# A change to a kernel

A Trainium2 kernel in raw Bass. Each change is traced through the code before it is run; then its result is given, and at the end why.

## The inputs

From the reference program:

~~~python
D_MODEL = 1024
BATCH = 1
SEQ = 256
DEPTH = 2
N_META = 16
LRU_WIDTH = D_MODEL
LRU_HEADS = 4
LRU_BLOCK = LRU_WIDTH // LRU_HEADS
LRU_C = 8.0
CONV_WIDTH = 4
GDN_HEADS = 8
GDN_HEAD_DIM = 128
GDN_WIDTH = GDN_HEADS * GDN_HEAD_DIM
GDN_CHUNK = 64
AB_SPLITS = (LRU_WIDTH, 2 * LRU_WIDTH, 2 * LRU_WIDTH + 3 * GDN_WIDTH,
             2 * LRU_WIDTH + 4 * GDN_WIDTH, 2 * LRU_WIDTH + 4 * GDN_WIDTH + GDN_HEADS)
AB_IN_COLS = 2 * LRU_WIDTH + 4 * GDN_WIDTH + 2 * GDN_HEADS
AB_MIX_WIDTH = LRU_WIDTH + GDN_WIDTH
S5_GROUP = 16
S5_STATE = 64
S5_GROUPS = D_MODEL // S5_GROUP
N_EXPERTS = 64
TOP_K = 8
N_GROUPS = 8
TOPK_GROUPS = 4
EXPERT_FF = 256
SHARED_FF = 256
ROUTED_SCALE = 2.5
ALPHA = (2.0 * DEPTH) ** 0.25
BETA = (8.0 * DEPTH) ** -0.25
N_EVEN = (DEPTH + 1) // 2
N_ODD = DEPTH // 2
LN_EPS = 1e-5
NORM_EPS = 1e-6
kernel_name = 'hybrid_rglru_gdn_s5_moe_deepnorm'
~~~

The reference program's inputs, by name, type and shape:

~~~text
x: float32 [1, 256, 1024]
meta_tokens: float32 [16, 1024]
ab_w_in: float32 [1, 1024, 6160]
ab_conv_w: float32 [1, 4, 1024]
ab_conv_b: float32 [1, 1024]
lru_w_r: float32 [1, 4, 256, 256]
lru_b_r: float32 [1, 1024]
lru_w_i: float32 [1, 4, 256, 256]
lru_b_i: float32 [1, 1024]
lru_lambda: float32 [1, 1024]
gdn_conv_w: float32 [1, 4, 3072]
gdn_a_log: float32 [1, 8]
gdn_dt_bias: float32 [1, 8]
gdn_norm_w: float32 [1, 128]
ab_w_out: float32 [1, 2048, 1024]
s5_lambda_re: float32 [1, 64, 64]
s5_lambda_im: float32 [1, 64, 64]
s5_log_dt: float32 [1, 64]
s5_b_re: float32 [1, 64, 64, 16]
s5_b_im: float32 [1, 64, 64, 16]
s5_c_re: float32 [1, 64, 16, 64]
s5_c_im: float32 [1, 64, 16, 64]
s5_d: float32 [1, 1024]
s5_w_out: float32 [1, 1024, 2048]
moe_w_router: float32 [2, 1024, 64]
moe_router_bias: float32 [2, 64]
moe_w_gate: float32 [2, 64, 1024, 256]
moe_w_up: float32 [2, 64, 1024, 256]
moe_w_down: float32 [2, 64, 256, 1024]
moe_shared_w_gate: float32 [2, 1024, 256]
moe_shared_w_up: float32 [2, 1024, 256]
moe_shared_w_down: float32 [2, 256, 1024]
ln_mix_g: float32 [2, 1024]
ln_mix_b: float32 [2, 1024]
ln_ffn_g: float32 [2, 1024]
ln_ffn_b: float32 [2, 1024]
~~~

## The kernel

This version passes the check below. Parts that the changes do not touch are left out, as marked.

~~~python
import math
from contextlib import ExitStack
import numpy as np
import concourse.bass as bass
from concourse import mybir
ALU = mybir.AluOpType
ACT = mybir.ActivationFunctionType
AX_X = mybir.AxisListType.X
F32 = mybir.dt.float32
I32 = mybir.dt.int32
U32 = mybir.dt.uint32
P = 128
# ... lines 13 to 15 left out
T = META + SEQ
# ... lines 17 to 21 left out
HEADS = 8
# ... lines 23 to 25 left out
IN_ORDER = ([m for i in range(DC) for m in (i, 24 + i)] + [m for i in range(DC) for m in (8 + i, 40 + i)]
            + [m for i in range(DC) for m in (16 + i, 32 + i)])
CHUNKS = ((0, META), (META, P), (META + P, P))
LEVELS = 6
HALF = P // 2
# ... lines 31 to 36 left out
E = 64
# ... lines 38 to 40 left out
AHEAD = 3
# ... lines 42 to 44 left out
SLOTS = 64
# ... lines 46 to 50 left out
WIDTHS = (2, 2) + 4 * (4, 2, 2, 2, 2) + (2, 2, 2, 2, 4)
STARTS = [sum(WIDTHS[:i]) for i in range(len(WIDTHS))]
UNITS = [range(j, j + n) for j, n in zip(STARTS, WIDTHS)]
PAIR_RANKS = sum(n for n in WIDTHS if n == 2)
# ... lines 55 to 97 left out
        self.eng, self.sem, self.n = eng, sem, 0
# ... lines 99 to 102 left out
class Signals:
    def __init__(self, nc, numbers, prefix="", at_end=False):
        self.nc, self.numbers, self.prefix, self.held, self.at_end = nc, numbers, prefix, [], at_end
    def __enter__(self):
        return self
    def __call__(self, name):
        self.held.append(self.nc.alloc_semaphore(self.prefix + name, num=self.numbers[len(self.held)]))
        return self.held[-1]
    def __exit__(self, *failed):
        if not failed[0]:
            self.nc.clear_and_free_semaphores(self.held)
# ... lines 114 to 118 left out
    odd, even, both = free[:ODD_STAGE], free[ODD_STAGE:-EXCHANGE], free[-EXCHANGE:]
# ... lines 120 to 123 left out
    link(v.scalar_tensor_tensor(out=w, in0=w, scalar=2.0, in1=e, op0=ALU.mult, op1=ALU.mult))
# ... lines 125 to 130 left out
        link(v.scalar_tensor_tensor(out=out, in0=out, scalar=log1p_coef(k), in1=w2, op0=ALU.add, op1=ALU.mult))
def log1p_end(v, link, out, w):
    link(v.scalar_tensor_tensor(out=out, in0=out, scalar=1.0, in1=w, op0=ALU.add, op1=ALU.mult))
def in_projection(nc, k, ctx, mem):
# ... lines 135 to 143 left out
    with ExitStack() as inner:
        sem = inner.enter_context(Signals(nc, mem["numbers"]["odd"]))
        upper, low = mem["upper"], mem["route_consts"]
        ps, sums = mem["bank"][0:4], mem["bank"][4:6]
# ... lines 148 to 188 left out
        with nc.Block(no_gpsimd_drain=True) as block:
            @block.sync
            def _(sp):
# ... lines 192 to 214 left out
                for n in range(SLOTS_IN, N):
# ... lines 216 to 221 left out
                    if n == 32:
                        sp.wait_ge(kept, 16)
                        for i in range(8):
                            src = k["s5_cf_dram"].rearrange("b a x (g s) -> b g (a x) s", g=2)[i // 2, i % 2]
                            sp.dma_start(smem["s5_wide"][16 * i:16 * i + 16].rearrange("p a x s -> p (a x) s"),
                                         src.unsqueeze(0).broadcast_to([16, DC * 2 * STEP, STATES])).then_inc(spread, 16)
# ... lines 228 to 230 left out
            def _(pe):
# ... lines 232 to 236 left out
                for n in range(N):
# ... lines 238 to 263 left out
                    if n % 2 == 1 and 3 <= n < 35:
# ... lines 265 to 268 left out
                        pe.matmul(sums[i % 2][:, 0:T], ones[:], sq[:, i % 2, :], start=True, stop=True).then_inc(summed, 1)
# ... lines 270 to 283 left out
            def _(act):
# ... lines 285 to 287 left out
                step = Chain(act, act_step)
# ... lines 289 to 292 left out
                for n in range(N + 2):
                    if n == 4:
                        act.wait_ge(proj_done, 5)
                        act.copy(bd[:], ps[0][0:BD_ROWS, 0:T]).then_inc(evacuated, 1)
                    if n < N:
                        m, src = IN_ORDER[n], ps[place(n) % 4][:, 0:T]
# ... lines 299 to 307 left out
                        elif m < 32:
                            act.activation(y[:, m - 24 + DC, :], src, ACT.Silu).then_inc(evacuated, 1)
                        else:
                            act.copy(y[:, m - 40, :], src).then_inc(evacuated, 1)
# ... lines 312 to 335 left out
                    if n - 1 in spread_at:
                        h = spread_at.index(n - 1)
                        act.wait_ge(s_bc, 2 * h + 1)
                        act.copy(gb[:, h, :], row_ps[h % 2][0][:, 0:T]).then_inc(s_gb, 1)
# ... lines 340 to 366 left out
            def _(dve):
                step = Chain(dve, conv_step)
# ... lines 369 to 396 left out
                for cs, n in enumerate(conv_at):
                    m = IN_ORDER[n]
                    dve.wait_ge(started, cs + 1)
                    src, dst = ps[place(n) % 4], qkv[:, m, :] if m < 24 else xa[:, m - 32, :]
# ... lines 401 to 422 left out
def group_mixers(nc, k, ctx, mem):
    qkv, xa, y, ring = mem["qkv"], mem["xa"], mem["y"], mem["dense"]
    ident, ident2, offmask, causal = mem["ident"], mem["ident2"], mem["offmask"], mem["causal"]
    keys, queries, values = qkv[:, 0:8, :], qkv[:, 8:16, :], qkv[:, 16:24, :]
    gb, kb = mem["gb"], mem["kb_o"]
    JOIN, AHEAD = LEVELS, 6
    SETS = [(1, 0, 4), (1, 4, 4), (2, 0, 4), (2, 4, 4), (0, 0, 8)]
    with ExitStack() as inner:
        sem = inner.enter_context(Signals(nc, mem["numbers"]["even"]))
        sb = lambda name, shape: inner.enter_context(nc.sbuf_tensor(name, shape, F32))
        bank = mem["bank"]
# ... lines 434 to 438 left out
        LT = view(mem["route_consts"], 0, 5, 4, P)
        X = view(upper, GATE_UP_5 - DC * P, 4, 4, HALF)
# ... lines 441 to 453 left out
        S = flat_values[:, 0:HEADS * P].rearrange("p (h d) -> p h d", h=HEADS)
# ... lines 455 to 479 left out
        masked = [w for w in work if w[0] < LEVELS]
# ... lines 481 to 490 left out
        with nc.Block(no_gpsimd_drain=True) as block:
            @block.sync
            def _(sp):
# ... lines 494 to 504 left out
                for name in EXPERT_CONSTS:
                    sp.dma_start(mem[name][:], k[name]).then_inc(mem["expert_consts"], 16)
# ... lines 507 to 516 left out
            def _(pe):
# ... lines 518 to 534 left out
                for i in range(12):
                    cc, q, half = i // 4, i // 2 % 2, i % 2
                    t0, n = CHUNKS[cc]
                    if i >= 4:
                        pe.wait_ge(s_tok, i - 3)
                    for h in range(4):
                        src = (keys, values)[q]
                        mm = pe.transpose(bank[i % 4][0:n, h * P:(h + 1) * P], src[:, 4 * half + h, t0:t0 + n], ident[:])
                    mm.then_inc(s_tt, 1)
                for s, (cc, h0, nh) in enumerate(SETS):
                    t0, n = CHUNKS[cc]
# ... lines 546 to 605 left out
                def solve_rhs(i):
                    cc, half = rec[i]
                    t0, n = CHUNKS[cc]
# ... lines 609 to 615 left out
                def new_values(i):
                    cc, half = rec[i]
                    t0, n = CHUNKS[cc]
# ... lines 619 to 630 left out
                def outputs(i):
                    cc, half = rec[i]
                    t0, n = CHUNKS[cc]
# ... lines 634 to 660 left out
                def turn(i):
# ... lines 662 to 668 left out
                    for h in range(4):
                        mm = pe.transpose(bank[turned_bank(i)][:, h * n:(h + 1) * n], o_rows[0:n, half, h * P:(h + 1) * P],
                                          ident[0:n, 0:n])
# ... lines 672 to 735 left out
            def _(act):
# ... lines 737 to 744 left out
                for s, (cc, h0, nh) in enumerate(SETS):
# ... lines 746 to 758 left out
                def values_in(i):
# ... lines 760 to 765 left out
                    act.copy(vn[0:n, half, :], bank[value_bank(i)][0:n, :]).then_inc(s_vnc, 1)
# ... lines 767 to 777 left out
                for i, (lv, s) in enumerate(work):
# ... lines 779 to 787 left out
                    act.copy(T1[rows, i % 2, cols], bank[i % 2][rows, cols]).then_inc(s_t1c, 1)
# ... lines 789 to 805 left out
            def _(pool):
# ... lines 807 to 811 left out
                for s, (cc, h0, nh) in enumerate(SETS):
# ... lines 813 to 817 left out
                for mi, (lv, s) in enumerate(masked):
# ... lines 819 to 821 left out
                    else:
                        i = place[masked[mi - AHEAD]]
                        pool.wait_ge(s_t1, i + 1)
                        if masked[mi - AHEAD][0] == 0:
                            pool.wait_ge(s_x2, 2 * (i + 1))
                    rows = slice(0, P) if s < 4 else slice(0, META)
                    src = near[:, s] if s < 4 else LT[rows, 4].rearrange("p a b -> p (a b)")[:, 0:nh * w].rearrange(
                        "p (h t) -> p h t", h=nh)
                    o = LTo[rows, mi % AHEAD, 0:nh * w].rearrange("p (h t) -> p h t", h=nh)
                    pool.tensor_tensor(o, src, offmask[rows, lv, 0:w].unsqueeze(1).broadcast_to([rows.stop, nh, w]),
# ... lines 832 to 836 left out
            def _(dve):
                step = Chain(dve, dve_step)
                link = step.done
# ... lines 840 to 842 left out
                for q, dst in enumerate((colg, colb)):
                    src = bank[q][:, 0:3 * HEADS].rearrange("p (c h) -> p c h", c=3)
                    link(dve.tensor_copy(dst[0:META, 0, :], src[0:META, 0, :]))
                    dve.tensor_copy(dst[:, 1:3, :], src[:, 1:3, :]).then_inc(s_colc, 1)
                    dve.wait_ge(s_colc, q + 1)
                for cc, (t0, n) in enumerate(CHUNKS):
                    link(dve.tensor_copy(egl[:, cc, :], gb[:, :, t0 + n - 1]))
                link(dve.tensor_copy(nbeg[:], colg[:]))
                dve.tensor_tensor(kd[:], egl[:], colg[:], ALU.subtract).then_inc(s_kdx, 1)
                for s, (cc, h0, nh) in enumerate(SETS):
                    t0, n = CHUNKS[cc]
                    d = LT[0:n, s].rearrange("p a b -> p (a b)")[:, 0:nh * n].rearrange("p (h t) -> p h t", h=nh)
                    link(dve.tensor_tensor(d, gb[0:n, h0:h0 + nh, t0:t0 + n],
# ... lines 856 to 863 left out
                for i in range(12):
                    cc, q, half = i // 4, i // 2 % 2, i % 2
                    t0, n = CHUNKS[cc]
# ... lines 867 to 873 left out
                for s, (cc, h0, nh) in enumerate(SETS):
# ... lines 875 to 906 left out
                def state_in(i):
# ... lines 908 to 910 left out
                    src = bank[6 + half][:].rearrange("p (h d) -> p h d", h=4)
                    if cc == 0:
                        dve.tensor_copy(sh, src).then_inc(s_sc, 1)
# ... lines 914 to 916 left out
                    dve.tensor_tensor(sh, sh, src, ALU.add).then_inc(s_sc, 1)
                for i, (lv, s) in enumerate(work):
# ... lines 919 to 921 left out
                    if lv == 0:
                        rows = slice(0, P) if s < 4 else slice(0, META)
                        idb = (ident2[:] if s < 4 else ident[rows, rows]).unsqueeze(1).broadcast_to([rows.stop, nh, w])
                        xx, yy = (X[:, s], Yn[:, s]) if s < 4 else (X0[:], Y0[:])
                        mi = masked.index(work[i])
# ... lines 927 to 976 left out
                def gate_rows(i):
                    cc, half = rec[i]
                    t0, n = CHUNKS[cc]
                    z = y[:, DC + 4 * half:DC + 4 * half + 4, t0:t0 + n]
# ... lines 981 to 983 left out
                def residual(m, q):
                    n = q * DC + m
                    dve.wait_ge(projected, n + 1)
                    src = bank[(2, 3, 0, 1)[m % (4 if q else 2)]][:, 0:T]
                    if q == 0:
                        dve.scalar_tensor_tensor(out=hT[:, m, :], in0=hT[:, m, :], scalar=ALPHA, in1=src,
                                                 op0=ALU.mult, op1=ALU.add).then_inc(added, 1)
                    else:
                        dve.tensor_tensor(hT[:, m, :], hT[:, m, :], src, ALU.add).then_inc(added, 1)
# ... lines 993 to 1042 left out
EXPERT_CONSTS = ("sort_par", "unit_first", "spread_pos", "slot_id", "tok", "pair_base")
def load_router(sp, k, mem, layer):
# ... lines 1045 to 1047 left out
    sp.dma_start(mem["after"][:], k["after"]).then_inc(loaded, 16)
def load_shared_gate_up(sp, k, mem, layer):
    w_gu, _ = shared_weights(mem)
    for q, name in enumerate(("sh_gate", "sh_up")):
# ... lines 1052 to 1054 left out
    _, w_dn = shared_weights(mem)
# ... lines 1056 to 1064 left out
def load_first_experts(sp, k, mem, layer, js=range(FIXED)):
# ... lines 1066 to 1069 left out
def layer_norm(mem, sem, sb):
    hN, acc, ones, ln, eps = mem["hT"], mem["acc"], mem["ones"], mem["ln_par"], mem["eps"]
    sums, sqs = mem["bank"][0:2]
# ... lines 1073 to 1075 left out
    def tensor(pe):
        for c in range(DC):
            pe.wait_ge(squared, c + 1)
            mm = pe.matmul(sqs[:, 0:T], ones[:], sq[:, c, :], start=(c == 0), stop=(c == DC - 1))
        mm.then_inc(sq_summed, 1)
    def scalar(act):
# ... lines 1082 to 1085 left out
        act.activation(rstd[:], sqs[:, 0:T], ACT.Ln, scale=1.0 / D, bias=eps[:, 2:3]).then_inc(logged, 1)
# ... lines 1087 to 1092 left out
    def vector(dve):
        dve.tensor_scalar(mean[:], sums[:, 0:T], 1.0 / D, None, ALU.mult).then_inc(meaned, 1)
# ... lines 1095 to 1103 left out
def expert_exchange(nc, mem, layer, held):
    W = T - first_token(layer)
    sem = held.enter_context(Signals(nc, mem["numbers"]["exchange"], f"x{layer}_", layer == DEPTH - 1))
    sb = lambda name, shape, dt=F32: held.enter_context(nc.sbuf_tensor(f"x{layer}_{name}", shape, dt))
    ex = {"xg": sb("xg", [P, 2, D]), "selw": sb("selw", [P, AHEAD, P]), "gsb": sb("gsb", [P, 2, W]), "hit": sb("hit", [P, W]),
          "sg": sb("sg", [P, 4, W]), "idf": sb("idf", [P, 1]), "idx": sb("idx", [P, 4, 1], I32)}
    for name in ("xg_zero", "going", "unit_selected", "rows_broadcast", "gates_in", "scatter_ready", "index_summed",
                 "index_ready"):
        ex[name] = sem(name)
# ... lines 1113 to 1119 left out
def shared_half(pe, mem, ex, hN, bank, j, cs=range(DC)):
    q, m = divmod(j, FC)
    W, w_gu = hN.shape[-1], shared_weights(mem)[0]
    for c in cs:
        mm = pe.matmul(bank[:, 0:W], w_gu[:, c, q * FF + m * P:q * FF + (m + 1) * P], hN[:, c, :],
                       start=(c == 0), stop=(c == DC - 1))
# ... lines 1126 to 1130 left out
def shared_gate(dve, mem, ex, banks, m, W):
    dve.wait_ge(ex["sh_act"], m + 1)
    dve.wait_ge(ex["sh_gu"], FC + m + 1)
    held = mem["shared_act"][:, m, 0:W]
    dve.tensor_tensor(held, held, banks[FC + m][:, 0:W], ALU.mult).then_inc(ex["sh_mul"], 1)
def is_wide(i):
    return int(len(UNITS[i]) == 4)
def select_unit(dve, mem, ex, i, shift):
    dve.tensor_scalar(ex["selw"][:, i % AHEAD, :], mem["spread_pos"][:, is_wide(i), :], shift, None,
                      ALU.is_equal).then_inc(ex["unit_selected"], 1)
def spread_unit(pe, mem, ex, i, banks, W):
    pe.wait_ge(ex["unit_selected"], i + 1)
    selw, pg = ex["selw"][:, i % AHEAD, :], mem["pg"]
    pe.matmul(banks[0][:, 0:W], selw[0:E], pg[0:E, 0:W], start=True, stop=True)
    pe.matmul(banks[1][:, 0:W], selw[E:], pg[E:, 0:W], start=True, stop=True).then_inc(ex["rows_broadcast"], 1)
def gates_in(act, ex, i, banks, W):
    act.wait_ge(ex["rows_broadcast"], i + 1)
    if i >= 2:
        act.wait_ge(ex["scatter_ready"], i - 1)
    act.copy(ex["gsb"][:, i % 2], banks[1][:, 0:W]).then_inc(ex["gates_in"], 1)
def place_unit(dve, mem, ex, i, banks, W):
    scatter_unit(dve, mem, ex, i, banks, W)
    locate_unit(dve, mem, ex, i, banks, W)
def scatter_unit(dve, mem, ex, i, banks, W):
    dve.wait_ge(ex["gates_in"], i + 1)
    mine = mem["slot_id"][:, is_wide(i):is_wide(i) + 1]
    dve.scalar_tensor_tensor(out=ex["sg"][:, i % 4, :], in0=banks[0][:, 0:W], scalar=mine, in1=ex["gsb"][:, i % 2],
                             op0=ALU.is_equal, op1=ALU.mult).then_inc(ex["scatter_ready"], 1)
def locate_unit(dve, mem, ex, i, banks, W):
    dve.wait_ge(ex["rows_broadcast"], i + 1)
    mine = mem["slot_id"][:, is_wide(i):is_wide(i) + 1]
    if i > 0:
        dve.wait_ge(ex["index_ready"], i)
    dve.scalar_tensor_tensor(out=ex["hit"][:], in0=banks[0][:, 0:W], scalar=mine, in1=mem["tok"][:, 0:W],
                             op0=ALU.is_equal, op1=ALU.mult, accum_out=ex["idf"][:]).then_inc(ex["index_summed"], 1)
    dve.wait_ge(ex["index_summed"], i + 1)
    if i >= 4:
        dve.wait_ge(ex["gathered"][i % 2], 16 * ((i - 4) // 2 + 1))
    dve.tensor_scalar_add(ex["idx"][:, i % 4, :], ex["idf"][:], OUTSIDE).then_inc(ex["index_ready"], 1)
# ... lines 1170 to 1175 left out
        bounds_check=T - 1, oob_is_err=False).then_inc(ex["gathered"][i % 2], 16)
def norm_and_route(nc, k, mem, layer, ex):
    first, tiles = first_token(layer), token_tiles(layer)
    W, NT = T - first, len(tiles)
    hN, ident, pg, ones, ln, eps = mem["hT"][:, :, first:], mem["ident"], mem["pg"], mem["ones"], mem["ln_par"], mem["eps"]
    with ExitStack() as inner:
# ... lines 1182 to 1188 stand in the diff
        key_ps, sort_ps = bank[5], bank[3]
        sq, mean, rstd = mem["acc"][:, :, 0:W], sb("mean", [P, W]), sb("rstd", [P, W])
        rows = rows_of(mem["acc"], 2)
        tail = sb("rows_tail", [META, D]) if NT > 2 else None
        row_tile = lambda tt: rows[:, tt, :] if tt < 2 else tail[:]
        wr, rb, after = (mem[n] for n in ("router_w", "router_b", "after"))
        wg = sb("wg", [P, DC, E]) if layer == DEPTH - 1 else view(mem["gate_up_5"], 0, DC, E)
        lgT = sb("logits", [E, W]) if layer == DEPTH - 1 else mem["gate_up_5"][0:E, DC * E:DC * E + W]
        bias = sb("logit_bias", [E, 1])
        bi, mb, mr = (sb(n, [P, NT, E]) for n in ("bi", "mb", "mr"))
        sg2 = sb("sel_gates", [P, NT, 2, E])
        sel, gt = sg2[:, :, 0, :], sg2[:, :, 1, :]
# ... lines 1201 to 1207 stand in the diff
        sort = mem["sort_par"]
        key_off, number, ranks, twice, extras = (sort[:, a:b] for a, b in (
            (0, 1), (1, 2), (2, 2 + E), (2 + E, 2 + E + P), (2 + E + P, 2 + 2 * E + P)))
        ahead, warm = halves_ahead(layer), sb("warm", [1, 1])
        loaded, gu_ready = mem["router_loaded"], mem["shared_gate_up_ready"]
        meaned, centred, squared, sq_summed, sd_ready, rooted, scaled, out = (sem(n) for n in (
            "meaned", "centred", "squared", "sq_summed", "deviation", "rooted", "scaled", "normed"))
# ... lines 1215 to 1222 stand in the diff
        gain = lambda c: ln[:, 4 * layer * DC + c:4 * layer * DC + c + 1]
        shift = lambda c: ln[:, (4 * layer + 1) * DC + c:(4 * layer + 1) * DC + c + 1]
        with nc.Block(no_gpsimd_drain=True) as block:
            @block.sync
            def _(sp):
                if layer > 0:
# ... lines 1229 to 1234 left out
            def _(pool):
# ... lines 1236 to 1239 left out
                for tt, (t0, n) in enumerate(tiles):
                    pool.wait_ge(rows_c, NT + tt + 1)
                    pool.dma_start(mem["rows_dram"][t0:t0 + n, :], row_tile(tt)[0:n]).then_inc(stored, 16)
# ... lines 1243 to 1248 left out
            def _(pe):
                pe.wait_ge(loaded, 48 * (layer + 1))
                for c in range(DC):
                    mm = pe.matmul(bias_ps[0:E, 0:1], wr[:, c, :], shift(c), start=(c == 0), stop=(c == DC - 1))
                mm.then_inc(biased, 1)
                for c in range(DC):
                    pe.wait_ge(squared, c + 1)
                    mm = pe.matmul(sqs[:, 0:W], ones[:], sq[:, c, :], start=(c == 0), stop=(c == DC - 1))
                mm.then_inc(sq_summed, 1)
                pe.wait_ge(weighed, 1)
                for c in range(DC):
                    pe.matmul(lg_ps[0:E, 0:W], wg[:, c, :], hN[:, c, :], start=(c == 0), stop=(c == DC - 1)).then_inc(logits, 1)
                pe.wait_ge(scored, 1)
                for tt, (t0, n) in enumerate(tiles):
                    mm = pe.transpose(sc_ps[0:n, tt * E:(tt + 1) * E], lgT[:, t0:t0 + n], ident[0:E, 0:E])
                mm.then_inc(score_turned, 1)
                def turn_rows(i):
                    half, tt = divmod(i, NT)
                    t0, n = tiles[tt]
# ... lines 1268 to 1270 left out
                    elif i >= 4:
                        pe.wait_ge(rows_c, i - 3)
                    for c in range(4):
                        mm = pe.transpose(row_ps[i][0:n, c * P:(c + 1) * P], hN[:, 4 * half + c, t0:t0 + n], ident[:])
                    mm.then_inc(rows_t, 1)
                for i in range(2 * NT):
# ... lines 1277 to 1302 stand in the diff
            @block.scalar
            def _(act):
                def normal(c):
                    act.wait_ge(scaled, c + 1)
                    act.activation(hN[:, c, :], hN[:, c, :], ACT.Identity, scale=gain(c), bias=shift(c)).then_inc(out, 1)
                for c in range(DC):
                    act.wait_ge(centred, c + 1)
                    act.activation(sq[:, c, :], hN[:, c, :], ACT.Square).then_inc(squared, 1)
                act.wait_ge(sq_summed, 1)
                act.activation(rstd[:], sqs[:, 0:W], ACT.Sqrt, scale=1.0 / D, bias=eps[:, 2:3]).then_inc(sd_ready, 1)
# ... lines 1313 to 1317 left out
                act.activation(lgT[:], lgT[:], ACT.Sigmoid, bias=bias[:, 0:1]).then_inc(scored, 1)
                for c in range(3, DC):
                    normal(c)
                for i in range(2 * NT):
                    half, tt = divmod(i, NT)
                    n = tiles[tt][1]
                    act.wait_ge(rows_t, i + 1)
# ... lines 1325 to 1335 stand in the diff
            def _(dve):
                step = Chain(dve, step_s)
                link = step.done
                dve.tensor_scalar(mean[:], sums[:, 0:W], 1.0 / D, None, ALU.mult).then_inc(meaned, 1)
                dve.wait_ge(meaned, 1)
                for c in range(DC):
                    dve.tensor_tensor(hN[:, c, :], hN[:, c, :], mean[:], ALU.subtract).then_inc(centred, 1)
# ... lines 1343 to 1348 stand in the diff
                dve.reciprocal(rstd[:], rstd[:]).then_inc(rooted, 1)
                dve.wait_ge(rooted, 1)
                for c in range(0, 4):
                    scale(c)
                dve.wait_ge(logits, DC)
                dve.tensor_tensor(lgT[:], lg_ps[0:E, 0:W], rstd[0:E], ALU.mult).then_inc(logit_in, 1)
                for c in range(4, DC):
                    scale(c)
                dve.wait_ge(score_turned, 1)
                sc = sc_ps[:, 0:NT * E].rearrange("p (t e) -> p t e", t=NT)
                link(dve.tensor_tensor(bi[:], sc, rb[:].unsqueeze(1).broadcast_to([P, NT, E]), ALU.add))
                for i in range(NT * GROUPS):
# ... lines 1361 to 1364 left out
                for tt in range(NT):
                    ins = dve.max(out=g8[:, tt, :], in_=gs[:, tt, :])
                link(ins)
                link(dve.memset(g8[:, :, TOP_GROUPS:], 3e30))
                for tt in range(NT):
                    ins = dve.match_replace(out=gm[:, tt, :], in_to_replace=g8[:, tt, :], in_values=gs[:, tt, :],
# ... lines 1371 to 1374 left out
                link(dve.scalar_tensor_tensor(out=flat(mb),
                                              in0=gm[:].rearrange("p t g -> p (t g)").unsqueeze(2).broadcast_to(
                                                  [P, NT * GROUPS, 8]),
                                              scalar=-2e30, in1=flat(bi), op0=ALU.mult, op1=ALU.add))
                for tt in range(NT):
                    ins = dve.max(out=t8[:, tt, :], in_=mb[:, tt, :])
                link(ins)
                for tt in range(NT):
                    ins = dve.match_replace(out=mr[:, tt, :], in_to_replace=t8[:, tt, :], in_values=mb[:, tt, :],
                                            imm_value=-3e30)
                link(ins)
                dve.tensor_tensor(sel, mr[:], mb[:], ALU.not_equal).then_inc(selected, 1)
# ... lines 1387 to 1417 stand in the diff
                dve.tensor_scalar(mem["unit_shift"][:], mem["unit_first"][:, 0:len(UNITS)], rank2[:, 0:1], None, ALU.add)
# ... lines 1419 to 1427 stand in the diff
    acc, ident, pg = mem["acc"], mem["ident"], mem["pg"]
    shift, xg, sg = mem["unit_shift"], ex["xg"], ex["sg"]
    gate_in, idf_ok, gathered = ex["gates_in"], ex["index_summed"], ex["gathered"]
    first, last, N = first_token(layer), layer == DEPTH - 1, len(UNITS)
    W = T - first
    PIECES = 2 * FC if last else DC
    total, out_rows = rows_of(mem["acc"], 2), rows_of(mem["hT"], 2)
    with ExitStack() as inner:
        sem = inner.enter_context(Signals(nc, mem["numbers"]["even"], f"e{layer}_", layer == DEPTH - 1))
        sb = lambda name, shape, dt=F32: inner.enter_context(nc.sbuf_tensor(f"e{layer}_{name}", shape, dt))
        bank = mem["bank"]
# ... lines 1439 to 1445 left out
        _, sh_down_w = shared_weights(mem)
# ... lines 1447 to 1456 left out
        rounds = more_rounds(k, mem, layer, sem, (addd, PIECES * N), PIECES, piece, dict(
            bank=bank, xg=xg, xgT=xgT, selw=ex["selw"], basew=ex["selw"][:, 1, :], gsb=ex["gsb"], hit=ex["hit"], sg=sg,
# ... lines 1459 to 1462 left out
        with nc.Block(no_gpsimd_drain=not last) as block:
            @block.sync
            def _(sp):
                def experts_after(i):
                    js = [j for j in LOADS[i] if j != SHARED_NEXT]
                    es = [expert_at(sp, mem, j) for j in js]
                    if js[0] in IN_HALVES:
                        for half, freed in enumerate((gu_low, gu)):
# ... lines 1471 to 1507 left out
            def _(pe):
                def broadcast(i):
# ... lines 1510 to 1512 left out
                    spread_unit(pe, mem, ex, i, spread_to(i), W)
                def turn(i):
# ... lines 1515 to 1518 left out
                    for c in range(DC):
                        mm = pe.transpose((t0b, t1b)[c // 4][:, (c % 4) * P:(c % 4 + 1) * P],
                                          xg[:, i % 2, c * P:(c + 1) * P], ident[:])
                    mm.then_inc(turned, 1)
                def gate_up(i):
                    n = P // len(UNITS[i])
                    for j in UNITS[i]:
# ... lines 1526 to 1533 left out
                    for c in range(DC):
                        for j in UNITS[i] if c == DC // 2 else ():
                            if j in IN_HALVES:
                                pe.wait_ge(gu_ready[SLOT_OF[j]], times_loaded(layer, j))
                        for e, j in enumerate(UNITS[i]):
# ... lines 1539 to 1563 left out
                def turn_act(i):
# ... lines 1565 to 1567 left out
                    for f in range(FC):
                        mm = pe.transpose(atb[:, f * P:(f + 1) * P], ac[:, f * P:(f + 1) * P], ident[:])
                    mm.then_inc(at, 1)
                def down(i):
                    n = P // len(UNITS[i])
                    for j in UNITS[i]:
# ... lines 1574 to 1580 left out
                    for h, yb in enumerate((y0b, y1b)):
                        for j in UNITS[i] if h == 1 else ():
                            if j in LAST_IN:
                                pe.wait_ge(dn_ready[SLOT_OF[j]], times_loaded(layer, j))
                        for f in range(FC):
                            for e, j in enumerate(UNITS[i]):
# ... lines 1587 to 1638 left out
            def _(act):
                def turned_in(i):
# ... lines 1641 to 1643 left out
                    act.copy(xgT[:, i % 2, 0:4, :], t0b[:].rearrange("p (c n) -> p c n", c=4)).then_inc(ev0, 1)
                turned_in(0)
                gates_in(act, ex, 2, spread_to(2), W)
                longest = rounds["longest"](act)
                for i in range(N):
# ... lines 1649 to 1659 left out
                    act.copy(aT[:], atb[:, 0:FF].rearrange("p (f n) -> p f n", f=FC)).then_inc(ate, 1)
                    if i + AHEAD < N:
                        gates_in(act, ex, i + AHEAD, spread_to(i + AHEAD), W)
# ... lines 1663 to 1665 left out
                    act.copy(ys[:, 0:BLOCK], y0b[:]).then_inc(ye0, 1)
# ... lines 1667 to 1670 left out
            def _(dve):
                def select(i):
                    dve.wait_ge(ex["rows_broadcast"], i - AHEAD + 1)
                    select_unit(dve, mem, ex, i, shift[:, i:i + 1])
# ... lines 1675 to 1714 left out
                select_unit(dve, mem, ex, 2, shift[:, 2:3])
# ... lines 1716 to 1744 left out
def final_norm(k, mem, sem, out, total, out_rows, parts, xg, xgT, addd, done):
# ... lines 1746 to 1772 left out
    def vector(dve):
# ... lines 1774 to 1782 left out
        for tile in range(2):
# ... lines 1784 to 1786 left out
            for half in range(2):
# ... lines 1788 to 1790 left out
                dve.scalar_tensor_tensor(out=by_row(out_rows[:, tile, columns]),
                                         in0=turned_columns[:, half * SLOTS:(half + 1) * SLOTS, :],
# ... lines 1793 to 1795 left out
def more_rounds(k, mem, layer, sem, main, PIECES, piece, buf):
    acc, ident, pg, base, slot_id, tok = (mem[n] for n in ("acc", "ident", "pg", "pair_base", "slot_id", "tok"))
    bank, xg, xgT, selw, basew, gsb, hit, sg, idf, idx, sl, ac, aT, ys, gu_w, dn_w = (buf[n] for n in (
        "bank", "xg", "xgT", "selw", "basew", "gsb", "hit", "sg", "idf", "idx", "sl", "ac", "aT", "ys", "gu_w", "dn_w"))
    t0b, t1b, gub, atb, y0b, y1b, c0b, c1b = bank
    W, last = T - first_token(layer), layer == DEPTH - 1
    gu_ready, dn_ready, passed = sem("round_gate_up_ready"), sem("round_down_ready"), sem("round_passed")
    round_set, picked, rows_bc, gate_in, placed, indexed, going, gathered = (sem(f"round_{n}") for n in (
        "set", "picked", "rows_broadcast", "gates_in", "placed", "indexed", "gather_going", "gathered"))
    turned, in_a, in_b, gu, silu, mul, at, ate = (sem(f"round_{n}") for n in (
        "turned", "turned_in_a", "turned_in_b", "gate_up", "silu", "gated", "act_turned", "act_in"))
    resummed = sem("round_rows_summed")
    dn, y_a, y_b, combined, added = (sem(f"round_{n}") for n in ("down", "y_in_a", "y_in_b", "combined", "added"))
    def longest(eng):
        return eng.value_load(mem["count"][0:1, 0:1], min_val=0, max_val=T + SLOTS // 2)
    def over_items(eng, longest, item, new_round=None, at_end=None):
        with eng.If(longest > SLOTS):
            eng.wait_ge(main[0], main[1])
            with eng.Fori(1, (longest + (SLOTS - 1)) // SLOTS) as r:
# ... lines 1815 to 1839 left out
    def tensor(pe, longest, summed):
        def item(p, n):
            pe.wait_ge(picked, n)
            pe.matmul(t0b[:, 0:W], selw[0:E, 0, :], pg[0:E, 0:W], start=True, stop=True)
            pe.matmul(t1b[:, 0:W], selw[E:, 0, :], pg[E:, 0:W], start=True, stop=True).then_inc(rows_bc, 1)
            pe.wait_ge(indexed, n)
            pe.wait_ge(gathered, n * 16)
            for c in range(DC):
                mm = pe.transpose((t0b, t1b)[c // 4][:, (c % 4) * P:(c % 4 + 1) * P],
                                  xg[:, 0, c * P:(c + 1) * P], ident[:])
# ... lines 1850 to 1853 left out
            for c in range(DC):
                for e in range(2):
                    half = slice(e * SLOTS, (e + 1) * SLOTS)
# ... lines 1857 to 1860 left out
            for f in range(FC):
                mm = pe.transpose(atb[:, f * P:(f + 1) * P], ac[:, f * P:(f + 1) * P], ident[:])
# ... lines 1863 to 1865 left out
            for h, yb in enumerate((y0b, y1b)):
                for f in range(FC):
                    for e in range(2):
                        half = slice(e * SLOTS, (e + 1) * SLOTS)
# ... lines 1870 to 1889 left out
    def scalar(act, longest, at_end=None):
        def item(p, n):
            act.wait_ge(rows_bc, n)
            act.copy(gsb[:, 0], t1b[:, 0:W]).then_inc(gate_in, 1)
            act.wait_ge(turned, n)
            act.copy(xgT[:, 0, 0:4, :], t0b[:].rearrange("p (c n) -> p c n", c=4)).then_inc(in_a, 1)
# ... lines 1896 to 1898 left out
            act.copy(aT[:], atb[:, 0:FF].rearrange("p (f n) -> p f n", f=FC)).then_inc(ate, 1)
            act.wait_ge(dn, n)
            act.copy(ys[:, 0:BLOCK], y0b[:]).then_inc(y_a, 1)
        over_items(act, longest, item, at_end=at_end)
    def vector(dve, longest, total, parts):
        def new_round(r):
            dve.tensor_scalar_add(pg[0:E, 0:W], pg[0:E, 0:W], -float(SLOTS)).then_inc(round_set, 1)
# ... lines 1906 to 1908 left out
        def item(p, n):
            dve.tensor_scalar(selw[:, 0, :], basew[:], 0.0, None, ALU.is_equal).then_inc(picked, 1)
            dve.wait_ge(gate_in, n)
            dve.tensor_scalar_add(basew[:], basew[:], -2.0).then_inc(placed, 1)
            dve.scalar_tensor_tensor(out=sg[:, 0, :], in0=t0b[:, 0:W], scalar=slot_id[:, 0:1], in1=gsb[:, 0],
                                     op0=ALU.is_equal, op1=ALU.mult).then_inc(placed, 1)
            dve.scalar_tensor_tensor(out=hit[:], in0=t0b[:, 0:W], scalar=slot_id[:, 0:1], in1=tok[:, 0:W],
                                     op0=ALU.is_equal, op1=ALU.mult, accum_out=idf[:]).then_inc(placed, 1)
            dve.wait_ge(placed, n * 3)
# ... lines 1918 to 1933 left out
        def sums_again():
            for m in range(PIECES):
                _, tile, _, columns = piece(m)
                dve.tensor_reduce(parts[:, m:m + 1], total[:, tile, columns], AX_X, ALU.add).then_inc(resummed, 1)
# ... lines 1938 to 1954 left out
    link(dve.scalar_tensor_tensor(out=r, in0=ku, scalar=-C1, in1=th, op0=ALU.mult, op1=ALU.add))
    link(dve.scalar_tensor_tensor(out=r, in0=ku, scalar=-C2, in1=r, op0=ALU.mult, op1=ALU.add))
    link(dve.scalar_tensor_tensor(out=r, in0=ku, scalar=-C3, in1=r, op0=ALU.mult, op1=ALU.add))
# ... lines 1958 to 2094 left out
    sb = lambda name, shape: ctx.enter_context(nc.sbuf_tensor(f"s5_{name}", shape, F32))
# ... lines 2096 to 2104 left out
def load_near(sp, k, mem):
    near = near_weights(mem)
    for i, src in enumerate((k["s5_cb_dram"], k["s5_c0"], k["s5_cw_dram"][0], k["s5_cw_dram"][1])):
        sp.dma_start(near[:, i], src).then_inc(mem["near_loaded"], 16)
# ... lines 2109 to 2122 left out
def s5_near_terms(pe, mem, late):
    s5, held = mem["s5"], near_weights(mem)
# ... lines 2125 to 2149 left out
def s5_mixer(nc, k, mem, ex, buffers):
    hT, ring = mem["hT"], mem["dense"]
    with ExitStack() as outer:
        first = first_token(DEPTH - 1)
        W, FS = T - first, first // STEP
# ... lines 2155 to 2297 left out
        with ExitStack() as inner:
            sem = glu
            mem["experts"] = ex.enter_context(nc.sbuf_tensor("experts1", [P, 4, 3 * D * FF // P], F32))
            ps, sums = mem["bank"][0:4], mem["bank"][4]
# ... lines 2302 to 2306 left out
            with nc.Block(no_gpsimd_drain=True) as block:
# ... lines 2308 to 2334 left out
                def _(act):
                    for m in range(2 * DC):
                        act.wait_ge(proj, m + 1)
                        if m < DC:
                            act.copy(val[:, m, :], product(m)).then_inc(taken, 1)
# ... lines 2340 to 2351 left out
def trunk(nc, k, out, phases=4):
    with ExitStack() as ctx:
        sb = lambda name, shape, dt=F32: ctx.enter_context(nc.sbuf_tensor(name, shape, dt))
        sem = lambda name: ctx.enter_context(nc.semaphore(name))
        mem = {
            "hT": sb("hT", [P, DC, T]), "dense": sb("dense_ring", [P, 2, DC, BLOCK]),
            "ident": sb("ident", [P, P]), "ones": sb("ones", [P, P]), "eps": sb("eps", [P, 3]),
            "ln_par": sb("ln_par", [P, 8 * DC]), "s5_d": sb("s5_d", [P, DC]),
            "s5_rho": sb("s5_rho", [P, S5_TILES]),
            "consts_loaded": sem("consts_loaded"), "rows_stored": sem("rows_stored"), "expert_consts": sem("expert_consts_loaded"),
# ... lines 2362 to 2409 left out
        ex = ctx.enter_context(ExitStack())
# ... lines 2411 to 2425 left out
def constants():
# ... lines 2427 to 2437 left out
    ex = np.arange(E)
# ... lines 2439 to 2445 left out
    return {
        "ident": np.eye(P, dtype=f), "ident2": np.tile(np.eye(HALF, dtype=f), (2, 1)), "offmask": offmask,
        "causal": (i[None, :] >= i[:, None]).astype(f), "sel8": sel8,
        "eps": np.tile(np.array([[NORM_EPS, NORM_EPS * P, LN_EPS]], f), (P, 1)),
        "after": (t[None, None, :] > tile_tok[:, :, None]).astype(f),
# ... lines 2451 to 2453 left out
        "unit_first": np.concatenate([np.tile(-first, (P, 1)), i[:, None] % E - first[None, 0:2]], axis=1).astype(f),
# ... lines 2455 to 2532 left out
~~~

## The check

Each version is built for the chip and then run in the instruction-level simulator with its race detector on. The run must end, and the outputs must be finite and agree with the reference within bounds. A version can fail by a data race, a semaphore race, a deadlock, NaN or inf, wrong values, a read of memory that it has not written, or a refusal by the build. The simulator fills memory that was never written with NaN and refuses most reads of bytes that still belong to an earlier tile. The race detector takes semaphore waits and drains, with what follows from them, as order. Queue order serves between TensorE's matmuls and transposes, except in the row-tile case below; on another engine it does not order a compute instruction's write after an earlier compute instruction's read, whatever the distance. It also counts as data races, when nothing orders them, two engines on one PSUM bank and 32-partition quadrant, reads included; two matmuls from different row tiles of one tiling mode into one bank and quadrant; and two Pool instructions in which different Q7 cores both read or both write the same 16 partitions, the cores being counted from each operand's start partition. A wait on an engine's compute instruction covers its earlier compute instructions. Most reads of SBUF or PSUM bytes last written under another tensor's name are refused, padding included.

## Change 1, to the kernel above

~~~diff
--- before.py
+++ after.py
@@ -1182,7 +1182,7 @@
         sem = inner.enter_context(Signals(nc, mem["numbers"]["odd"], f"r{layer}_"))
         sb = lambda name, shape, dt=F32: inner.enter_context(nc.sbuf_tensor(f"r{layer}_{name}", shape, dt))
         bank = mem["bank"]
-        sums, sqs, lg_ps, bias_ps, sc_ps, rank_ps, both_ps = (bank[b] for b in (4, 5, 6, 7, 0, 5, 3))
+        sums, sqs, lg_ps, bias_ps, sc_ps, place_ps, row_places_ps, both_ps = (bank[b] for b in (4, 5, 6, 7, 0, 5, 4, 3))
         row_ps = [bank[b] for b in (1, 2, 3, 7, 1, 2)]
         sh_ps = [bank[b] for b in (6, 4, 5, 3)]
         spread_ps = ((bank[1], bank[2]), (bank[7], bank[0]))
@@ -1201,7 +1201,7 @@
         m8 = sb("m8", [P, NT * GROUPS, 8])
         gs, g8, gm = (sb(n, [P, NT, GROUPS]) for n in ("gs", "g8", "gm"))
         t8, ws = sb("t8", [P, NT, 8]), sb("ws", [P, NT])
-        maskT = sb("maskT", [E, W])
+        lifted = sb("lifted", [E, W])
         cm, key, rank, extra = (sb(n, [E, 1]) for n in ("cm", "key", "rank", "extra"))
         keys, above, at_rank = (sb(n, [E, E]) for n in ("keys", "above", "at_rank"))
         row, rank2 = sb("row", [1, E]), sb("rank2", [P, 1])
@@ -1215,8 +1215,8 @@
         weighed, biased, bias_in, logits, logit_in, scored = (sem(n) for n in (
             "weights_scaled", "bias_summed", "bias_in", "logits_summed", "logits_scaled", "scored"))
         score_turned, rows_t, rows_c, stored = sem("scores_turned"), sem("rows_turned"), sem("rows_copied"), mem["rows_stored"]
-        step_s, selected, gated, ranked, masked, placed = (sem(n) for n in (
-            "step", "selected", "gated", "ranked", "mask_in", "placed"))
+        step_s, selected, gated, ranked, located, placed, gates_spread, counted = (sem(n) for n in (
+            "step", "selected", "gated", "ranked", "places_by_token", "placed", "gates_spread", "counted"))
         keyed, spread, placed_by, sorted_, maxed = (sem(n) for n in (
             "keys_ready", "keys_spread", "ranks_ready", "sorted", "count_ready"))
         warmed, ordered, asked = sem("table_held"), sem("order_ready"), sem("gather_asked")
@@ -1277,26 +1277,36 @@
                     turn_rows(i)
                 pe.wait_ge(selected, 1)
                 for tt, (t0, n) in enumerate(tiles):
-                    mm = pe.matmul(rank_ps[0:E, 0:W], sel[0:n, tt, :], after[0:n, tt, 0:W],
-                                   start=(tt == 0), stop=(tt == NT - 1))
+                    for src, (_, held) in enumerate(tiles[:tt + 1]):
+                        mm = pe.matmul(place_ps[0:n, tt * E:(tt + 1) * E], after[0:held, src, t0:t0 + n], sel[0:held, src, :],
+                                       start=(src == 0), stop=(src == tt))
+                mm.then_inc(ranked, 1)
+                pe.wait_ge(located, 1)
+                for tt, (t0, n) in enumerate(tiles):
+                    mm = pe.transpose(row_places_ps[0:E, t0:t0 + n], sel[0:n, tt, :], ident[0:n, 0:n])
                 mm.then_inc(ranked, 1)
                 pe.wait_ge(gated, 1)
                 pe.wait_ge(rows_c, 3)
                 for tt, (t0, n) in enumerate(tiles):
                     mm = pe.transpose(both_ps[:, t0:t0 + n], sg2[0:n, tt].rearrange("p q e -> p (q e)"), ident[0:n, 0:n])
                 mm.then_inc(ranked, 1)
-                pe.wait_ge(placed, 2)
-                pe.wait_ge(rows_c, 2 * NT)
-                for i in range(2):
-                    spread_unit(pe, mem, ex, i, spread_ps[i], W)
                 pe.wait_ge(mem["expert_consts"], 16 * len(EXPERT_CONSTS))
                 pe.wait_ge(keyed, 1)
                 pe.matmul(key_ps[0:E, 0:E], ones[0:E, 0:E], keys[:], start=True, stop=True).then_inc(spread, 1)
-                pe.wait_ge(masked, 1)
+                pe.wait_ge(placed, 1)
+                pe.wait_ge(rows_c, 2 * NT)
+                pe.wait_ge(ex["unit_selected"], 2)
+                for i in range(2):
+                    pe.matmul(spread_ps[i][0][:, 0:W], ex["selw"][0:E, i], pg[0:E, 0:W], start=True, stop=True).then_inc(
+                        ex["rows_broadcast"], 1)
+                pe.wait_ge(placed, 2)
                 pe.wait_ge(placed_by, 2)
                 pe.matmul(sort_ps[:, 2 * E:2 * E + 1], twice, rank[:], start=True, stop=True)
                 pe.matmul(sort_ps[0:1, 0:E], number, at_rank[:], start=True, stop=True)
                 pe.matmul(sort_ps[0:1, E:2 * E], cm[:], at_rank[:], start=True, stop=True).then_inc(sorted_, 1)
+                for i in range(2):
+                    pe.matmul(spread_ps[i][1][:, 0:W], ex["selw"][E:, i], pg[E:, 0:W], start=True, stop=True).then_inc(
+                        gates_spread, 1)
                 pe.wait_ge(gu_ready, 32 * (layer + 1))
                 for j in range(ahead):
                     shared_half(pe, mem, ex, hN, sh_ps[j], j)
@@ -1325,11 +1335,13 @@
                     src = row_ps[i][0:n, :].rearrange("p (c q r) -> p c q r", c=4, r=DC)
                     dst = row_tile(tt)[0:n].rearrange("p (r c q) -> p c q r", r=DC, c=DC)[:, 4 * half:4 * half + 4]
                     act.copy(dst, src).then_inc(rows_c, 1)
-                act.wait_ge(ranked, 2)
-                act.copy(maskT[:], both_ps[0:E, 0:W]).then_inc(masked, 1)
+                act.wait_ge(counted, 1)
+                act.copy(pg[0:E, 0:W], row_places_ps[0:E, 0:W]).then_inc(placed, 1)
+                act.wait_ge(ranked, 3)
                 act.copy(pg[E:, 0:W], both_ps[E:, 0:W]).then_inc(placed, 1)
                 for i in range(2):
-                    gates_in(act, ex, i, spread_ps[i], W)
+                    act.wait_ge(gates_spread, i + 1)
+                    act.copy(ex["gsb"][:, i], spread_ps[i][1][:, 0:W]).then_inc(ex["gates_in"], 1)
                 for m in range(min(ahead, FC)):
                     shared_silu(act, mem, ex, sh_ps, m, W)
             @block.vector
@@ -1343,6 +1355,10 @@
                 def scale(c):
                     dve.wait_ge(logits, c + 1)
                     dve.tensor_tensor(hN[:, c, :], hN[:, c, :], rstd[:], ALU.mult).then_inc(scaled, 1)
+                dve.wait_ge(mem["expert_consts"], 16 * len(EXPERT_CONSTS))
+                fixed = mem["unit_first"]
+                for i in range(2):
+                    select_unit(dve, mem, ex, i, fixed[:, len(UNITS) + i:len(UNITS) + i + 1])
                 dve.wait_ge(biased, 1)
                 dve.tensor_copy(bias[:], bias_ps[0:E, 0:1]).then_inc(bias_in, 1)
                 dve.wait_ge(sd_ready, 1)
@@ -1387,31 +1403,25 @@
                 dve.wait_ge(selected, 1)
                 link(dve.tensor_tensor(gt, sc, sel, ALU.mult))
                 link(dve.tensor_reduce(ws[:], gt, AX_X, ALU.add))
+                dve.wait_ge(ranked, 1)
+                dve.scalar_tensor_tensor(out=sel, in0=place_ps[:, 0:NT * E].rearrange("p (t e) -> p t e", t=NT), scalar=1.0,
+                                         in1=sel, op0=ALU.add, op1=ALU.mult).then_inc(located, 1)
                 link(dve.reciprocal(ws[:], ws[:]))
                 link(dve.tensor_scalar(ws[:], ws[:], SCALE, None, ALU.mult))
                 dve.tensor_tensor(gt, gt, ws[:].unsqueeze(2).broadcast_to([P, NT, E]), ALU.mult).then_inc(gated, 1)
-                dve.wait_ge(mem["expert_consts"], 16 * len(EXPERT_CONSTS))
-                fixed = mem["unit_first"]
-                for i in range(2):
-                    select_unit(dve, mem, ex, i, fixed[:, len(UNITS) + i:len(UNITS) + i + 1])
-                dve.wait_ge(masked, 1)
-                dve.scalar_tensor_tensor(out=pg[0:E, 0:W], in0=rank_ps[0:E, 0:W], scalar=1.0, in1=maskT[:],
-                                         op0=ALU.add, op1=ALU.mult).then_inc(placed, 1)
-                dve.wait_ge(placed, 2)
-                link(dve.tensor_reduce(cm[:], pg[0:E, 0:W], AX_X, ALU.max))
+                dve.wait_ge(ranked, 2)
+                dve.tensor_reduce(cm[:], row_places_ps[0:E, 0:W], AX_X, ALU.max).then_inc(counted, 1)
+                dve.wait_ge(counted, 1)
                 link(dve.scalar_tensor_tensor(out=key[:], in0=cm[:], scalar=float(E), in1=key_off, op0=ALU.mult,
                                               op1=ALU.add))
                 dve.tensor_scalar(keys[:], ident[0:E, 0:E], key[:, 0:1], None, ALU.mult).then_inc(keyed, 1)
-                locate_unit(dve, mem, ex, 0, spread_ps[0], W)
                 dve.wait_ge(spread, 1)
                 dve.scalar_tensor_tensor(out=above[:], in0=key_ps[0:E, 0:E], scalar=key[:, 0:1], in1=ones[0:E, 0:E],
                                          op0=ALU.is_gt, op1=ALU.mult, accum_out=rank[:]).then_inc(placed_by, 1)
                 dve.wait_ge(placed_by, 1)
                 dve.tensor_scalar(at_rank[:], ranks, rank[:, 0:1], None, ALU.is_equal).then_inc(placed_by, 1)
-                locate_unit(dve, mem, ex, 1, spread_ps[1], W)
                 for i in range(2):
-                    scatter_unit(dve, mem, ex, i, spread_ps[i], W)
-                link(dve.tensor_scalar(extra[:], rank[:], PAIR_RANKS - 0.5, float(SLOTS // 2), ALU.is_gt, ALU.mult))
+                    locate_unit(dve, mem, ex, i, spread_ps[i], W)
                 dve.wait_ge(sorted_, 1)
                 dve.tensor_copy(mem["order"][:], sort_ps[0:1, 0:E]).then_inc(ordered, 1)
                 link(dve.tensor_copy(rank2[:], sort_ps[:, 2 * E:2 * E + 1]))
@@ -1419,9 +1429,12 @@
                 link(dve.tensor_tensor(row[:], sort_ps[0:1, E:2 * E], extras[0:1], ALU.add))
                 link(dve.tensor_reduce(rank2[0:1], row[:], AX_X, ALU.max))
                 dve.tensor_copy(mem["count"][:], rank2[0:1]).then_inc(maxed, 1)
-                dve.wait_ge(ex["rows_broadcast"], 2)
-                link(dve.scalar_tensor_tensor(out=pg[0:E, 0:W], in0=maskT[:], scalar=extra[:, 0:1], in1=pg[0:E, 0:W],
-                                              op0=ALU.mult, op1=ALU.add))
+                dve.wait_ge(placed_by, 2)
+                link(dve.tensor_scalar(extra[:], rank[:], PAIR_RANKS - 0.5, float(SLOTS // 2), ALU.is_gt, ALU.mult))
+                link(dve.tensor_scalar(lifted[:], pg[0:E, 0:W], 0.0, extra[:, 0:1], ALU.is_gt, ALU.mult))
+                link(dve.tensor_tensor(pg[0:E, 0:W], pg[0:E, 0:W], lifted[:], ALU.add))
+                for i in range(2):
+                    scatter_unit(dve, mem, ex, i, spread_ps[i], W)
                 for m in range(ahead - FC):
                     shared_gate(dve, mem, ex, sh_ps, m, W)
 def experts(nc, k, mem, layer, ex, out=None):
~~~

### Trace

1. The hunks, in order.
- Bank names: `rank_ps` (bank 5) becomes `place_ps` (bank 5), and `row_places_ps` is added on bank 4.
- `maskT` becomes `lifted`, also [E, W].
- Semaphores: `masked` goes; `located`, `gates_spread` and `counted` come.
- PE: places are computed token-major in bank 5, then transposed to bank 4, then the `both_ps` transposes follow. The key matmul moves up, the two row spreads come next, then the sort, then the two gate spreads.
- ACT: `pg[0:E]` is copied from bank 4, `pg[E:]` from bank 3, and `gsb` after `gates_spread`.
- DVE: the first two `select_unit` calls move up. `sel` becomes places in place. `cm` is taken from bank 4, both locates follow the ranking, and the lift and scatters come last.

2. Counting matmuls. Tiles in layer 0 are two of 128 and one of 16 (`tail` is [META, D]). For tt=0 there is one matmul; for tt=1, src 0 and 1; for tt=2, src 0, 1 (K=128) and 2 (K=16), M=16. `lhsT` is `after[0:held, src, t0:t0+n]`, [held, n]; `rhs` is [held, 64]; the output is [n, 64]. Later tiles hold no earlier token, so stopping at src==tt gives the former count. Each group finishes before the next `start=True` clears the bank's bits, and the Trainium skill's PSUM page says that clears bits and not data. Columns 0:192 fit one bank. Row tiles all start at row 0, so no pair comes from different row tiles of one mode.

3. Does DVE read unwritten PSUM? `place_ps[:, 0:NT*E]` reads partitions 16..127 of columns 128:192, which the tt=2 group does not write. The same bank tensor received `sqs[:, 0:W]` on all partitions with W=272, so those bytes are finite sums of squares. The resulting rows of `sel` are padding: every later transpose takes `sel[0:n]` or `sg2[0:n]`. In layer 1, NT should be 2 and all 128 rows are written.

4. In-place write of `sel`. PE reads it in the counting matmuls; DVE overwrites after `dve.wait_ge(ranked, 1)`, which sits on the last of them. DVE's own earlier reader, `gt = sc*sel`, is linked. PE reads the new values after `located` 1. It is legal: one PSUM input, one SBUF input. DVE's `gt` writes meanwhile touch other bytes of `sg2`.

5. `ranked` values: 1 counting, 2 places transposed, 3 both. DVE waits 1, then 2; ACT waits 3. `gated` is issued before DVE waits for 2, and PE reaches 2 needing only `located`. Nothing circles here.

6. Bank 5. Before it: ACT's Sqrt read of `sqs` is behind `sd_ready`, which DVE awaited before `selected`. After it: the key matmul waits `keyed`, later on DVE than the `place_ps` read. If `ahead` reaches it, `shared_half` 2 comes after `placed_by` 2, past DVE's read of `key_ps`.

7. Bank 4. `sums` was read by DVE for `mean`, long before `located`. The transposes fill [0:64, 0:W] whole. DVE reduces, ACT copies only after `counted` 1, so the two readers never overlap. PE next writes bank 4 after `placed` 1. All three parties are kept apart.

8. Bank 3. `both_ps` waits `rows_c` 3 for `row_ps[2]`, as that transpose used bank 3. ACT reads it, giving `placed` 2; the sort waits `placed` 2. DVE touches it only after `sorted_`. Does `shared_half` 3 overwrite the sort while DVE reads? No wait for that is printed on either side of the change; the value of `halves_ahead` is left out. The order of sort matmul, DVE read and shared halves has the same synchronisation as before the diff, so the diff opens no new overlap there.

9. Spread banks. The row spreads write banks 1 and 7 after `rows_c` 2*NT, so all ACT reads of `row_ps` are finished. The gate spreads write banks 2 and 0; bank 0's reader, the `gt` multiply, precedes `keyed`. Rows use row tile 0, gates row tile 64, and no bank gets both in this burst. Bank 0's older K=64 transposes were followed by `score_turned`, awaited by DVE, whose `keyed` PE awaited. While DVE locates from banks 1 and 7, PE's sort and gate spreads write 3, 2, 0 and ACT's copies read 3, 2 and 0: disjoint.

10. `pg` lower half. ACT writes it (`placed` 1), and PE reads after that wait. DVE's `lifted` reads it and the add rewrites it. The removed `wait_ge(ex["rows_broadcast"], 2)` is a question: `locate_unit` for i=1 waits `rows_broadcast` 2 earlier on DVE, which also carries ACT's write through PE. The gate spreads read `pg[E:]`, other partitions. The rewritten lift, (pg>0)*extra + pg, equals mask*extra + pg, since selected places are at least 1.

11. `selw` and the changed meaning of `rows_broadcast`. It now fires before the gate matmul reads `selw[E:, i]`. In `experts`, `select(3)` waits only `rows_broadcast` 1 and overwrites slot 0. Is the gate matmul ordered before it? `scatter_unit` waits `gates_in` 1 and 2 on DVE; ACT raised those after `gates_spread` 1 and 2. That chain covers both slots. `unit_selected` 2 is awaited by PE before the row spreads, and the moved selects wait for `expert_consts`, so `spread_pos` and `unit_first` have landed.

12. `gates_in` keeps two increments, and `gates_in(act, ex, 2, ...)` still waits `rows_broadcast` 3 and `scatter_ready` 1. The `gsb` slots 0 and 1 are first-written here. The locates run back to back: i=1 waits `index_ready` 1 before reusing `hit` and `idf`.

13. Deadlock run. DVE: counted, keyed, waits `spread`. PE: `ranked` 3 needs `gated` and ACT's row copies; then `keyed`, `spread`, `placed` 1 (ACT after `counted`), rows. DVE ranks, reaches `placed_by` 2, locates on `rows_broadcast`. PE: `placed` 2 (ACT after `ranked` 3), `placed_by` 2, sort, gates. ACT copies the gates; DVE takes the sort, lifts, scatters. Every wait has an earlier source. `placed` has only ACT as source now, in queue order.

14. `extra` reads `rank` after `placed_by` 1 was awaited, and its chain is linked. `tensor_scalar` with an immediate and a [P, 1] scalar is the form the Vector page allows for scalar operands. `lifted` takes `maskT`'s space.

15. Semaphore numbers. The printed `sem(...)` calls total 8+6+3+8+5+3 = 33, against 31. `Signals` indexes `numbers["odd"]`, whose length `ODD_STAGE` is left out; a short list would fail the build. No printed line shows it to be short.

16. Weighing. No printed path gives a race, a stall or a wrong value. The riskiest new access is the later overwrite of `selw` after a `rows_broadcast` that no longer covers the gate matmul, closed by `dve.wait_ge(ex["gates_in"], i + 1)` in `scatter_unit`. The remaining doubts are the unseen semaphore budget and unseen Pool lines. The forecast is a pass.

Verdict before the run: it passes the check (chance of passing: 82 in 100).

### Result

The version passed the check. It also gave the right result on a Trainium2 chip.

## Why change 1 passed

A near version failed with a data race:

~~~text
PsumBankConflict: PSUM bank conflict (core 0): Activation READ(banks) and the earlier DVE READ(banks) both use PSUM bank 4, partitions 0-31, and nothing orders them: the earlier instruction is DVE instruction #469 and engine Activation is only synchronized with DVE instructions through #465.
Prior Instruction I-4314 : DVE TensorReduce wait:S[r0_ranked]>=2 out=[dt.float32@r0_cm_set:[[1, 64], [1, 1]]] in=[dt.float32@banks_set+2048:[[4096, 64], [1, 272]]] op=AluOpType.max axis=AxisListType.X  update:S[r0_step]++1
[cut]
~~~

From that version to this one:

~~~diff
--- before.py
+++ after.py
@@ -1216,6 +1216,6 @@
             "weights_scaled", "bias_summed", "bias_in", "logits_summed", "logits_scaled", "scored"))
         score_turned, rows_t, rows_c, stored = sem("scores_turned"), sem("rows_turned"), sem("rows_copied"), mem["rows_stored"]
-        step_s, selected, gated, ranked, located, placed, gates_spread = (sem(n) for n in (
-            "step", "selected", "gated", "ranked", "places_by_token", "placed", "gates_spread"))
+        step_s, selected, gated, ranked, located, placed, gates_spread, counted = (sem(n) for n in (
+            "step", "selected", "gated", "ranked", "places_by_token", "placed", "gates_spread", "counted"))
         keyed, spread, placed_by, sorted_, maxed = (sem(n) for n in (
             "keys_ready", "keys_spread", "ranks_ready", "sorted", "count_ready"))
@@ -1336,5 +1336,5 @@
                     dst = row_tile(tt)[0:n].rearrange("p (r c q) -> p c q r", r=DC, c=DC)[:, 4 * half:4 * half + 4]
                     act.copy(dst, src).then_inc(rows_c, 1)
-                act.wait_ge(ranked, 2)
+                act.wait_ge(counted, 1)
                 act.copy(pg[0:E, 0:W], row_places_ps[0:E, 0:W]).then_inc(placed, 1)
                 act.wait_ge(ranked, 3)
@@ -1411,5 +1411,6 @@
                 dve.tensor_tensor(gt, gt, ws[:].unsqueeze(2).broadcast_to([P, NT, E]), ALU.mult).then_inc(gated, 1)
                 dve.wait_ge(ranked, 2)
-                link(dve.tensor_reduce(cm[:], row_places_ps[0:E, 0:W], AX_X, ALU.max))
+                dve.tensor_reduce(cm[:], row_places_ps[0:E, 0:W], AX_X, ALU.max).then_inc(counted, 1)
+                dve.wait_ge(counted, 1)
                 link(dve.scalar_tensor_tensor(out=key[:], in0=cm[:], scalar=float(E), in1=key_off, op0=ALU.mult,
                                               op1=ALU.add))
~~~

Bank 4 now holds the transposed places, and two engines read it: DVE in `dve.tensor_reduce(cm[:], row_places_ps[0:E, 0:W], AX_X, ALU.max)` and ACT in `act.copy(pg[0:E, 0:W], row_places_ps[0:E, 0:W])`. Both need the second `ranked` increment. In the near version both waited on exactly that, `act.wait_ge(ranked, 2)` and `dve.wait_ge(ranked, 2)`, so nothing ordered them.

The message names the pair: an Activation read of bank 4, partitions 0-31, against DVE instruction #469, the TensorReduce into `r0_cm` with wait `r0_ranked` >=2. Its input offset 2048 is 4 x 512 fp32, the start of bank 4. It updated `r0_step`, on which ACT has no printed wait.

This version signals the reduce with `.then_inc(counted, 1)` and puts `act.wait_ge(counted, 1)` before the copy. DVE's own `dve.wait_ge(counted, 1)` replaces the old `link`, so `key` still reads a finished `cm`. PE reuses bank 4 only after `placed` 1, raised by that copy.

The rule comes from the check text and the message: two engines on one PSUM bank and 32-partition quadrant need an order, reads included. The Trainium skill's PSUM page agrees, measuring the error for a ScalarE read with a VectorE read. The near version on a chip is not run.

The trace in hindsight. The forecast was right. Step 7 decided it: "DVE reduces, ACT copies only after `counted` 1, so the two readers never overlap", which is the protection the near version lacked. Step 16 ranked the `selw` overwrite as riskiest; its closing chain through `gates_in` holds, though no run shows that line removed. The recount gives 33 semaphores against 31, six counting matmuls for three tiles, and the banks as stated. The result settles the semaphore budget of step 15, where `ODD_STAGE` is left out, and for the checker the bank 3 order of step 8, which rested on the unseen `halves_ahead`. Step 3's "NT should be 2" for layer 1 was a guess, since `token_tiles` is left out.

To carry over. When a change gives a PSUM bank and 32-partition quadrant a second reader on another engine, check that waits or drains, with what follows from them, order one read after the other, since a shared wait on the producer alone leaves the two reads unordered.
